# A change to a kernel

A Trainium2 kernel in raw Bass. Each change is traced through the code before it is run; then its result is given, and at the end why.

## The inputs

From the reference program:

~~~python
D_MODEL = 1024
BATCH = 1
SEQ = 512
DEPTH = 2
CHUNK = 64
Q_BLOCK = 128
N_HEADS = 8
QK_NOPE_DIM = 128
QK_ROPE_DIM = 64
V_HEAD_DIM = 128
Q_LORA_RANK = 512
KV_LORA_RANK = 256
ROPE_THETA = 10000.0
MAX_POS_OFFSET = 16384
CONV_WIDTH = 3
D_FF = ((8 * D_MODEL // 3 + 255) // 256) * 256
RMS_EPS = 1e-6
N_MLA_LAYERS = (DEPTH + 1) // 2
N_CONV_LAYERS = DEPTH // 2
MLA_IN_DIM = Q_LORA_RANK + KV_LORA_RANK + QK_ROPE_DIM
kernel_name = "hybrid_mla_shortconv_swiglu_trunk"
_drawn_inputs = setup_inputs
def setup_inputs(seed: int = 0) -> dict:
    key = jax.random.key(seed)
    ks = jax.random.split(key, 24)
    def w(k, shape, fan_in):
        return jax.random.normal(k, shape, jnp.float32) * (fan_in ** -0.5)
    def gain(k, shape):
        return 1.0 + 0.05 * jax.random.normal(k, shape, jnp.float32)
    x = jax.random.normal(ks[0], (BATCH, SEQ, D_MODEL), jnp.float32)
    offset = jax.random.randint(ks[1], (BATCH, 1), 0, MAX_POS_OFFSET, dtype=jnp.int32)
    positions = (offset + jnp.arange(SEQ, dtype=jnp.int32)[None, :]).astype(jnp.int32)
    L_a, L_b = N_MLA_LAYERS, N_CONV_LAYERS
    return {
        "x": x,
        "positions": positions,
        "mla_norm": gain(ks[2], (L_a, D_MODEL)),
        "mla_w_in": w(ks[3], (L_a, D_MODEL, MLA_IN_DIM), D_MODEL),
        "mla_g_cq": gain(ks[4], (L_a, Q_LORA_RANK)),
        "mla_g_ckv": gain(ks[5], (L_a, KV_LORA_RANK)),
        "mla_w_uq": w(ks[6], (L_a, Q_LORA_RANK, N_HEADS * (QK_NOPE_DIM + QK_ROPE_DIM)), Q_LORA_RANK),
        "mla_w_ukv": w(ks[7], (L_a, KV_LORA_RANK, N_HEADS * (QK_NOPE_DIM + V_HEAD_DIM)), KV_LORA_RANK),
        "mla_w_o": w(ks[8], (L_a, N_HEADS * V_HEAD_DIM, D_MODEL), N_HEADS * V_HEAD_DIM),
        "conv_norm": gain(ks[9], (L_b, D_MODEL)),
        "conv_w_in": w(ks[10], (L_b, D_MODEL, 3 * D_MODEL), D_MODEL),
        "conv_w": w(ks[11], (L_b, CONV_WIDTH, D_MODEL), CONV_WIDTH),
        "conv_w_out": w(ks[12], (L_b, D_MODEL, D_MODEL), D_MODEL),
        "ffn_norm": gain(ks[13], (DEPTH, D_MODEL)),
        "ffn_w_gate": w(ks[14], (DEPTH, D_MODEL, D_FF), D_MODEL),
        "ffn_w_up": w(ks[15], (DEPTH, D_MODEL, D_FF), D_MODEL),
        "ffn_w_down": w(ks[16], (DEPTH, D_FF, D_MODEL), D_FF),
        "final_norm": gain(ks[17], (D_MODEL,)),
    }
def setup_inputs(seed=0):
    import zlib
    import numpy as np
    out = dict(_drawn_inputs(seed))
    spreads = {}
    factors = {'mla_norm': 3.256,
     'mla_g_cq': 5.611,
     'mla_g_ckv': 3.639,
     'ffn_norm': 3.196,
     'conv_norm': 4.398}
    for name, (base, spread) in spreads.items():
        noise = np.random.default_rng([zlib.crc32(name.encode()), seed]).standard_normal(out[name].shape)
        drawn = base * np.exp(spread * noise) if base else spread * noise
        out[name] = __import__('jax').numpy.asarray(drawn.astype(out[name].dtype))
    for name, factor in factors.items():
        out[name] = (out[name] * factor).astype(out[name].dtype)
    return out
~~~

## The kernel

This version passes the check below. Parts that the changes do not touch are left out, as marked.

~~~python
from collections import Counter
from contextlib import ExitStack, contextmanager
import math
import numpy as np
import concourse.bass as bass
from concourse import mybir
F32 = mybir.dt.float32
F32R = mybir.dt.float32r
I32 = mybir.dt.int32
ALU = mybir.AluOpType
ACT = mybir.ActivationFunctionType
AX_X = mybir.AxisListType.X
ds = bass.ds
P = 128
SEQ = 512
TOK = SEQ // P
D = 1024
KD = D // P
HEADS, NOPE, ROPE, VDIM = 8, 128, 64, 128
QRANK, KVRANK = 512, 256
KQ, KKV = QRANK // P, KVRANK // P
D_FF = (8 * D // 3 + 255) // 256 * 256
KF = D_FF // P
CONV = 3
EPS = 1e-6
SCALE = 1.0 / math.sqrt(NOPE + ROPE)
HALF = ROPE // 2
SLOT = KD * 2 * P
# ... lines 29 to 41 left out
FREQ, SIGN, HALF_PI, HEAD_MASK = N_VEC, N_VEC + 1, N_VEC + 2, N_VEC + 3
N_COLS = N_VEC + 5
# ... lines 44 to 52 left out
K_PAIRS = KD // 2
HT = SEQ // 2
BLOCK = K_PAIRS * P
X_B11, X_B12, X_B21, X_B22, X_T1, X_T2, X_T3, X_T4, X_FORMS = range(9)
X_PAIR = X_FORMS * HT
TILE_BYTES = SEQ * 4
PHASE = 256
PLACE = 32
SUMS_AT = [0, 6 * TILE_BYTES]
FORMS_AT = 12 * TILE_BYTES + PLACE
INNER_AT = FORMS_AT + 2 * K_PAIRS * X_PAIR * 4
INNER_HI_AT = PLACE
# ... lines 65 to 70 stand in the diff
PI_BELOW = 3.1415925
# ... lines 72 to 77 stand in the diff
LATENT_BANKS, KEY_BANK, CQ_BANKS = (4, 5), 6, (1, 2, 0, 3)
W_O_BANKS, DOWN_BANKS, CONV_OUT_BANKS = ((4, 5), (2, 6)), ((4, 5), (6, 7)), ((0, 1), (2, 3))
GATE_BANK, UP_BANK = 4, 0
ROUND_USES = dict(b0=6, b1=3, b2=3, b3=3, b4=2, b5=2, b6=2, b7=4)
PROB = [[h * 1280 + x for x in (0, 128, 384, 768)] for h in range(2)]
def two_pi_parts():
    rest, parts = 2 * math.pi, []
# ... lines 85 to 90 left out
class Tally:
    def __init__(self):
        self.base, self.here, self.per, self.i = Counter(), Counter(), {}, None
    def add(self, name, k=1):
        self.here[name] += k
        return self.now(name)
    def now(self, name):
        n = self.base[name] + self.here[name]
        per = self.per.get(name, 0)
        return n if self.i is None or not per else self.i * per + n
# ... lines 101 to 115 left out
def build(nc, x, head_in, positions, weights_in, out):
    with ExitStack() as ctx:
        def sb(name, cols, dt=F32):
            return ctx.enter_context(nc.sbuf_tensor(name, [P, cols], dt))
        def sem(name):
            return ctx.enter_context(nc.semaphore(name))
# ... lines 122 to 125 left out
        vec, xT = head[:, 0:N_COLS], head[:, N_COLS:N_COLS + KD * SEQ]
        numbers = sb("numbers", 9 * TOK + 4)
        assert (nc.sbuf_base - arena_at) % PHASE == 0
        def placed(name, at, cols, dt=F32R):
            return nc.alloc_sbuf_tensor_at(name, [P, cols], dt, offset=arena_at + at)
        a_hi, a_lo = (placed(n, MIXER_IN_AT + i * KD * TILE_BYTES, KD * SEQ) for i, n in enumerate(("a_hi", "a_lo")))
        mid_hi, mid_lo = (placed(n, at, MID_TILES * SEQ) for n, at in zip(("mid_hi", "mid_lo"), MID_AT))
        oo_hi, oo_lo = (placed(n, at, HEADS * SEQ) for n, at in zip(("oo_hi", "oo_lo"), HEAD_OUT_AT))
        u_hi, u_lo = (placed(n, at, KD * SEQ) for n, at in zip(("u_hi", "u_lo"), CONV_AT))
        inner, inner_lo = placed("inner", INNER_AT, KF * SEQ, F32), placed("inner_lo", INNER_AT, KF * SEQ)
        inner_hi = placed("inner_hi", INNER_HI_AT, KF * SEQ)
        x_hi, x_lo = (placed(n, FORMS_AT + i * K_PAIRS * X_PAIR * 4, K_PAIRS * X_PAIR) for i, n in enumerate(("x_hi", "x_lo")))
# ... lines 138 to 143 stand in the diff
        block_hi, block_lo = ([t[:, i * SLOT:(i + 1) * SLOT] for t in split_slots] for i in range(2))
        w_hi, w_lo = ([t[:, PLACE // 4 + i * SLOT:PLACE // 4 + (i + 1) * SLOT] for t in split_slots] for i in range(2))
        work = sb("work", 6 * SEQ)
        cos = sb("cos", SEQ)
        rstd = sb("rstd", SEQ)
        acc = sb("acc", SEQ)
        ident, ones = sb("ident", P), sb("ones", P)
        row_max, exp_bias, row_sum, row_inv = (placed(n, SOFTMAX_AT + 32 * i, 8, F32)
                                               for i, n in enumerate(("row_max", "exp_bias", "row_sum", "row_inv")))
        (token_rms, token_sum, x_scale, x_scale2, latent_sum, latent_rms, latent_scale, query_sum, query_scale) = (
            numbers[:, k * TOK:(k + 1) * TOK] for k in range(9))
        eps, act_scratch = numbers[:, 9 * TOK:9 * TOK + 1], numbers[:, 9 * TOK + 1:9 * TOK + 2]
# ... lines 156 to 161 stand in the diff
        x_tokens = [work[:, j % 3 * D:(j % 3 + 1) * D] for j in range(TOK)]
        query_squares = [acc[:, :], sq[:, :], work[:, 3 * SEQ:4 * SEQ], work[:, 4 * SEQ:5 * SEQ]]
        def piece(t, i):
            s, c0, c1 = FIRST_PIECES[i]
            return t[s][:, c0:c1]
        def final_x(m):
            return raw[m // TOK][:, m % TOK * SEQ:(m % TOK + 1) * SEQ]
# ... lines 169 to 174 stand in the diff
        def gain(name, m):
            return vec[:, ds(m + VEC[name], 1)] if not isinstance(m, int) else vec[:, VEC[name] + m:VEC[name] + m + 1]
        SWAPPED = ((slice(0, ROPE), slice(ROPE, P)), (slice(ROPE, P), slice(0, ROPE)))
        def tap(t, m):
            return vec[:, VEC["conv_w"] + t * KD + m:VEC["conv_w"] + t * KD + m + 1]
# ... lines 180 to 191 left out
        hi_split = [sem(f"hi_split{s}") for s in range(2)]
        w_split = [sem(f"w_split{s}") for s in range(2)]
        piece_split[3], piece_split[4] = w_split
        chunk_done = [sem(f"chunk_done{s}") for s in range(2)]
        drained = [sem(f"drained{b}") for b in range(8)]
# ... lines 197 to 199 left out
        taps_started = sem("taps_started")
# ... lines 201 to 227 left out
        out_stored = sem("out_stored")
        formed = [sem(f"formed{s}") for s in range(2)]
        sums_hi = [sem(f"sums_hi{s}") for s in range(2)]
        sums_split = [sem(f"sums_split{s}") for s in range(2)]
# ... lines 232 to 237 stand in the diff
        own = sem("own")
        block = ctx.enter_context(nc.Block())
        @block.sync
        def _(sp):
            T = Tally()
            def load_x(i):
                cols = slice(N_COLS + X_PIECES[i][0] * SEQ if i else 0, N_COLS + X_PIECES[i][1] * SEQ)
                sp.dma_start(head[:, cols], head_in[:, cols]).then_inc(x_loaded[i], 16)
            def load(s, c, n=SLOT):
                wait(sp, w_split[s], T.add(f"slot{s}") - 1)
# ... lines 248 to 255 left out
            def load_piece(i):
                sl, c0, c1 = FIRST_PIECES[i]
                sp.dma_start(piece(raw, i), weights_in[sl, :, c0:c1]).then_inc(piece_loaded[i], 16)
# ... lines 259 to 293 left out
        def _(pool):
# ... lines 295 to 297 left out
            def do(instruction):
                instruction.then_inc(own, 1)
                n[0] += 1
                pool.wait_ge(own, n[0])
# ... lines 302 to 310 left out
            key, turned_key, part = tile(work, 0), tile(work, 1), tile(work, 2)
            pool.wait_ge(trig_done, 3)
            pool.wait_ge(drained[KEY_BANK], 1)
# ... lines 314 to 316 left out
            pool.tensor_tensor(turned_key, turned_key, part, ALU.add).then_inc(key_rotated, 1)
# ... lines 318 to 320 left out
            def split(s, n=SLOT):
                pool.wait_ge(hi_split[s], T.add(f"slot{s}") - 1)
                pool.tensor_tensor(w_lo[s][:, 0:n], raw[s][:, 0:n], w_hi[s][:, 0:n], ALU.subtract).then_inc(w_split[s], 1)
            T = Tally()
            T.add("slot0", 3)
            T.add("slot1", 3)
            split(0, UQ_N)
            T.add("rope")
            with T.loop(pool, PAIRS - 1, slot0=1, slot1=1, rope=1):
# ... lines 330 to 335 stand in the diff
            T = Tally()
            def open_bank(b):
                wait(pe, drained[b], T.add(f"b{b}") - 1)
            def taken(b):
                pe.wait_ge(drained[b], T.now(f"b{b}"))
            def product(o, lhs, rhs, start, stop):
                pe.matmul(o, lhs[0], rhs[0], start=start, stop=False, skip_group_check=True)
                pe.matmul(o, lhs[0], rhs[1], start=False, stop=False, skip_group_check=True)
                return pe.matmul(o, lhs[1], rhs[0], start=False, stop=stop, skip_group_check=True)
            def slot(s, c0):
# ... lines 346 to 351 left out
            def chunk(s, banks, buf, ks=range(KD), first=True, last=True, ready=None, n0=0):
                pe.wait_ge(w_split[s], T.add(f"slot{s}"))
                if first:
                    for b in banks:
                        open_bank(b)
                k_tiles(s, banks, buf, ks, first, last, ready, n0).then_inc(chunk_done[s], 1)
            def k_tiles(s, banks, buf, ks, first, last, ready=None, n0=0):
                for n, k in enumerate(ks):
                    if ready is not None and buf is X:
                        pe.wait_ge(x_split, ready + k // 2 * 2 + 1)
                    elif ready is not None:
                        pe.wait_ge(operand_ready, ready + k + 1)
                    for m, b in enumerate(banks):
                        mm = product(bank[b][:, :], slot(s, ((n0 + n) * len(banks) + m) * P), operand(buf, k),
                                     first and n == 0, last and n == len(ks) - 1)
                return mm
            def stat(b, tiles):
                if tiles:
                    pe.wait_ge(squares_added, T.add("added", tiles))
                open_bank(b)
                pe.matmul(bank[b][:, :], ones[:, :], acc[:, :], start=True, stop=True).then_inc(stat_summed, 1)
            def token_stat(b, squares):
                open_bank(b)
                for j in range(TOK):
                    mm = pe.matmul(bank[b][:, j:j + 1], squares[:, j * P:(j + 1) * P], ones[:, 0:1], start=True, stop=True)
                mm.then_inc(stat_summed, 1)
            def spread(b, diagonals):
                open_bank(b)
                for j in range(TOK):
                    pe.wait_ge(token_scales, T.add("scales"))
                    mm = pe.matmul(bank[b][:, j * P:(j + 1) * P], ones[:, :], diagonals[:, j * P:(j + 1) * P], start=True, stop=True)
# ... lines 383 to 390 left out
            for i, (k0, k1) in enumerate(((0, 1), (1, 2), (2, 4), (4, KD))):
                pe.wait_ge(piece_split[i], 1)
                mm = k_tiles(0, LATENT_BANKS, A, range(k0, k1), k0 == 0, k1 == KD, 0, n0=k0)
# ... lines 394 to 412 left out
            made = KD
            def key(s, h):
                b = K_BANKS[h]
                open_bank(b)
                for k in range(KKV):
                    mm = product(bank[b][:, :], slot(s, (k * 4 + h) * P), operand(LATENT, k), k == 0, k == KKV - 1)
# ... lines 419 to 421 left out
            def query(s, m, latents=None):
                b = Q_BANKS[m]
                open_bank(b)
                for k in range(KQ):
                    if latents is not None:
                        pe.wait_ge(drained[latents[k][0]], latents[k][1])
                    mm = product(bank[b][:, :], slot(s, (k * 3 + m) * P), operand(A, k), k == 0, k == KQ - 1)
# ... lines 429 to 472 left out
            def heads(turned, values_taken):
                for b, n in values_taken:
                    pe.wait_ge(drained[b], n)
                for h, o in enumerate(HEAD_BANKS):
# ... lines 477 to 479 left out
                    for j in range(TOK):
                        v0, p0, n = VV + (j * 2 + h) * VDIM, PT[h] + j * SEQ, SEQ - j * P
                        mm = product(bank[o][:, j * P:], tuple(t[:, v0:v0 + VDIM] for t in MID),
# ... lines 483 to 499 left out
            with T.loop(pe, PAIRS - 1, slot0=1, slot1=1, rope=1, probs=8, **ROUND_USES):
# ... lines 501 to 509 left out
                pe.wait_ge(w_split[1], T.add("slot1"))
# ... lines 511 to 517 left out
            def output(s, m, ks):
# ... lines 519 to 521 left out
                for k in ks:
                    mm = product(bank[b][:, :], slot(s, (k * 2 + m) * P), operand(HEAD_OUT, k), k == 0, k == HEADS - 1)
                return mm
            early, half = range(HEADS - 2), (HEADS - 2) // 2
            pe.wait_ge(w_split[0], T.add("slot0"))
# ... lines 527 to 530 left out
            pe.wait_ge(w_split[1], T.add("slot1"))
# ... lines 532 to 539 left out
            last_two = range(HEADS - 2, HEADS)
            output(0, 0, last_two)
            output(0, 1, last_two).then_inc(chunk_done[0], 1)
            output(1, 1, early[half:])
            output(1, 0, last_two)
# ... lines 545 to 557 stand in the diff
                for b in range(b0, b0 + 4):
                    open_bank(b)
                block_product(p, blocks, 1, X_B11, True).then_inc(product_done[1], 1)
                pe.wait_ge(sums_split[s], T.add(f"sums{s}"))
                block_product(q, block_sums, 0, X_T1, True).then_inc(product_done[5], 1)
                block_product(r, blocks, 2, X_B21, True).then_inc(product_done[2], 1)
                pe.wait_ge(product_copied, T.add("copied"))
                block_product(p, block_sums, 1, X_T2, False).then_inc(product_done[6], 1)
                pe.wait_ge(product_copied, T.add("copied"))
                block_product(q, block_sums, 2, X_B22, False).then_inc(product_done[3], 1)
                block_product(t, blocks, 3, X_T4, True)
                pe.wait_ge(product_copied, T.add("copied"))
                block_product(p, blocks, 0, X_T3, False).then_inc(chunk_done[s], 1)
            def ffn(made):
# ... lines 572 to 574 left out
                pe.wait_ge(x_split, T.add("x", 2 * K_PAIRS))
                with T.loop(pe, KF // 2 - 1, slot0=1, slot1=1, sums0=1, sums1=1, copied=6,
                            b0=1, b1=1, b2=1, b3=1, b4=1, b5=1, b6=1, b7=1):
                    winograd(0, GATE_BANK)
                    winograd(1, UP_BANK)
                with T.loop(pe, 2, slot0=3, slot1=3, b4=1, b5=1, b6=1, b7=1):
                    for c in range(6):
# ... lines 582 to 584 left out
                        else:
                            pe.wait_ge(w_split[c % 2], T.add(f"slot{c % 2}"))
                            for m, b in enumerate(banks):
                                for n, k in enumerate(ks):
                                    if c < 3 and m == 0:
                                        pe.wait_ge(operand_ready, made + k + 1)
                                    mm = product(bank[b][:, :], slot(c % 2, (n * 2 + m) * P), operand(INNER, k), False, k == KF - 1)
# ... lines 592 to 601 stand in the diff
                    chunk(s, CONV_OUT_BANKS[s], CONV_IN, ready=made)
            made += KD
            made = ffn(made)
            for j in range(TOK):
# ... lines 606 to 621 left out
        def _(act):
            T = Tally()
            def split(s, n=SLOT):
                k = T.add(f"slot{s}")
                act.wait_ge(raw_loaded[s], (k - 1) * 16)
                act.wait_ge(chunk_done[s], k - 1)
                act.activation(w_hi[s][:, 0:n], raw[s][:, 0:n], ACT.Copy).then_inc(hi_split[s], 1)
            def rms(b, width):
                act.wait_ge(stat_summed, T.add("stat"))
                act.activation(bank[b][:, :], bank[b][:, :], ACT.Sqrt, bias=eps[:, 0:1], scale=1.0 / width).then_inc(rms_done, 1)
            def token_rms_of(b, width):
                act.wait_ge(stat_summed, T.add("stat"))
                act.activation(token_rms[:, :], bank[b][:, 0:TOK], ACT.Sqrt, bias=eps[:, 0:1], scale=1.0 / width).then_inc(drained[b], 1)
            def take(dst, src, scale=1.0):
                act.activation(dst, src, ACT.Copy, scale=scale).then_inc(hi_taken, 1)
# ... lines 637 to 640 left out
            def banks_used(uses):
                for b, n in uses.items():
                    T.add(b, n)
# ... lines 644 to 793 left out
            def x_operands(k, banks, norm, split_next):
                buf, half = x_form[k % 2], X_PAIR // 2
                def part_hi(n):
                    cols = slice(k * X_PAIR + n * half, k * X_PAIR + (n + 1) * half)
# ... lines 798 to 818 left out
            def blocks_hi(s):
                k = T.add(f"slot{s}")
                act.wait_ge(formed[s], T.add(f"formed{s}"))
                act.wait_ge(chunk_done[s], k - 1)
                act.activation(block_hi[s][:, :], raw[s][:, :], ACT.Copy).then_inc(hi_split[s], 1)
            def sums_hi_of(s):
                act.activation(s_hi[s][:, :], sums, ACT.Copy).then_inc(sums_hi[s], 1)
            def copy(g, n):
                b = (GATE_BANK, UP_BANK)[g] + (n == 5)
                act.wait_ge(product_done[n], T.add(f"p{n}"))
                act.activation(copies[g][(1, 5, 6).index(n)], bank[b][:, 0:HT], ACT.Copy).then_inc(product_copied, 1)
            def copy_last(g):
                b = (GATE_BANK, UP_BANK)[g]
                act.wait_ge(drained[b + 2], T.add(f"b{b + 2}"))
                act.wait_ge(chunk_done[g], T.now(f"slot{g}"))
                act.activation(copies[g][0], bank[b][:, 0:HT], ACT.Copy).then_inc(drained[b], 1)
                T.add(f"b{b}")
# ... lines 836 to 861 left out
            def ffn(layer):
# ... lines 863 to 866 left out
                act.wait_ge(drained[1], T.add("b1"))
                for m in range(2):
                    act.activation(tile(work, 3 + m), tile(work, 3 + m), ACT.Silu).then_inc(silu_done, 1)
# ... lines 870 to 882 left out
                ready = layer * (KF - 2)
                inner_his(range(2), ready)
                copy(1, 6)
                inner_his(range(2, HELD), ready)
                copy_last(1)
                inner_his(range(HELD, 12), ready)
                split(1)
                inner_his(range(12, KF), ready)
                banks_used({f"b{b}": rest for g in (GATE_BANK, UP_BANK) for b in (g + 1, g + 3)})
# ... lines 892 to 907 stand in the diff
            act.wait_ge(token_scaled, 1)
            for j in range(TOK):
                act.wait_ge(tokens_turned, j + 1)
                act.activation(y_half(j, 1), bank[j][:, :], ACT.Copy, scale=query_scale[:, j:j + 1]).then_inc(right_ready, 1)
        @block.vector
        def _(v):
            T = Tally()
            def do(instruction):
                instruction.then_inc(step, 1)
                T.add("step")
            def settle():
                v.wait_ge(step, T.now("step"))
            def drain(b, instruction):
                instruction.then_inc(drained[b], 1)
                T.add(f"b{b}")
            def ready(instruction):
                instruction.then_inc(operand_ready, 1)
                T.add("operand")
            def all_ready():
                v.wait_ge(operand_ready, T.now("operand"))
            def landed(*banks):
                for b in banks:
                    v.wait_ge(drained[b], T.now(f"b{b}"))
            def done(s):
                v.wait_ge(chunk_done[s], T.now(f"slot{s}"))
            def split(s, n=SLOT):
                v.wait_ge(hi_split[s], T.add(f"slot{s}") - 1)
                v.tensor_tensor(w_lo[s][:, 0:n], raw[s][:, 0:n], w_hi[s][:, 0:n], ALU.subtract).then_inc(w_split[s], 1)
            def at(t, m):
                return t[:, ds(m * SEQ, SEQ)]
# ... lines 938 to 944 left out
            def clear_acc():
                wait(v, squares_added, T.now("added"))
                do(v.memset(acc[:, :], 0.0))
                settle()
# ... lines 949 to 954 left out
            def inverse_rms(b):
                v.wait_ge(rms_done, T.add("rms"))
                drain(b, v.reciprocal(rstd[:, :], bank[b][:, :]))
                landed(b)
            def scaled(m, b):
                drain(b, v.tensor_tensor(tile(work, m), bank[b][:, :], rstd[:, :], ALU.mult))
            def taken():
                v.wait_ge(hi_taken, T.add("taken"))
            def lo(dst, src, hi):
                return v.tensor_tensor(dst, src, hi, ALU.subtract)
            def rotate(dst, tmp, src, b=None):
                do(v.tensor_tensor(dst, src, cos[:, :], ALU.mult))
                for to, of in SWAPPED:
                    part = v.tensor_tensor(tmp[to, :], src[of, :], sin[of, :], ALU.mult)
# ... lines 969 to 1066 left out
            def rotary_queries():
# ... lines 1068 to 1072 left out
                for h in range(2):
                    for half in (0, ROPE):
                        own_dims, other = (slice(half + g * HALF, half + (g + 1) * HALF) for g in (h, 1 - h))
# ... lines 1076 to 1149 left out
            def add_result(b, m):
                drain(b, v.tensor_tensor(at(xT, m), bank[b][:, :], at(xT, m), ALU.add))
            def add_scaled(b, m):
                t = tile(work, b % 2)
                drain(b, v.tensor_tensor(t, bank[b][:, :], rstd[:, :], ALU.mult))
                landed(b)
                v.tensor_tensor(at(xT, m), t, at(xT, m), ALU.add).then_inc(result_added, 1)
                T.add("result")
            def added():
                v.wait_ge(result_added, T.now("result"))
# ... lines 1160 to 1164 left out
            def x_forms(k):
                buf = x_form[k % 2]
                b11, b12, b21, b22, t1, t2, t3, t4 = (buf[:, n * HT:(n + 1) * HT] for n in range(X_FORMS))
                v.wait_ge(x_scaled, T.add("scaled", 2))
                do(v.tensor_tensor(t1, b12, b11, ALU.subtract))
                do(v.tensor_tensor(t3, b22, b12, ALU.subtract))
                settle()
# ... lines 1172 to 1177 stand in the diff
                v.wait_ge(x_hi_made, T.add("x"))
                v.tensor_tensor(x_lo[:, cols], x_form[k % 2][:, own], x_hi[:, cols], ALU.subtract).then_inc(x_split, 1)
            def mixer_out(all_banks):
                for c in range(K_PAIRS):
                    banks = all_banks[c % 2]
                    done(c % 2)
                    for h, b in enumerate(banks):
                        add_result(b, 2 * c + h)
                    if c < K_PAIRS - 1:
                        split(c % 2)
                    x_rest_of(c, 0)
                    x_forms(c)
                    add_squares([tile(work, 4), tile(work, 5)])
                    if c == K_PAIRS - 1:
                        split(c % 2)
                    x_rest_of(c, 1)
            def forms(s):
                blocks = [raw[s][:, k * BLOCK:(k + 1) * BLOCK] for k in range(4)]
                s1, s2, s4 = (sums[:, k * BLOCK:(k + 1) * BLOCK] for k in range(3))
                a21, a11, a12, a22 = blocks
                v.wait_ge(raw_loaded[s], T.now(f"slot{s}") * 16)
                wait(v, sums_split[1 - s], T.now(f"sums{1 - s}"))
                do(v.tensor_tensor(s1, a21, a22, ALU.add))
                settle()
                do(v.tensor_tensor(s2, s1, a11, ALU.subtract))
                do(v.tensor_tensor(a21, a11, a21, ALU.subtract))
                settle()
                v.tensor_tensor(s4, a12, s2, ALU.subtract).then_inc(formed[s], 1)
# ... lines 1206 to 1211 stand in the diff
                forms(0)
                done(0)
                inverse_rms(4)
                scaled(3, 0)
                scaled(4, 1)
# ... lines 1217 to 1219 left out
                for b in range(2):
                    v.wait_ge(silu_done, T.add("silu"))
                    drain(2 + b, v.tensor_tensor(tile(inner, b), bank[2 + b][:, :], tile(work, 3 + b), ALU.mult))
                landed(2, 3)
            def gate_times_rms(m, banks):
                landed(*banks)
                t = tile(work, 3 + m)
                v.tensor_tensor(t, t, rstd[:, :], ALU.mult).then_inc(gate_scaled, 1)
            def top_left(g, dst):
                v.wait_ge(product_copied, T.add("copied"))
                v.wait_ge(product_done[2], T.add("p2"))
                b = (GATE_BANK, UP_BANK)[g] + 2
                drain(b, v.tensor_tensor(dst(0, 0), bank[b][:, 0:HT], copies[g][0], ALU.add))
            def top_right(g, dst):
                v.wait_ge(product_copied, T.add("copied", 2))
                v.wait_ge(product_done[3], T.add("p3"))
                b = (GATE_BANK, UP_BANK)[g] + 1
                drain(b, v.tensor_tensor(dst(0, 1), bank[b][:, 0:HT], copies[g][2], ALU.add))
            def bottom(g, dst):
                done(g)
                b = (GATE_BANK, UP_BANK)[g]
                v.wait_ge(drained[b], T.add(f"b{b}"))
                do(v.tensor_tensor(dst(1, 1), copies[g][0], copies[g][1], ALU.add))
                drain(b + 3, v.tensor_tensor(dst(1, 0), bank[b + 3][:, 0:HT], copies[g][0], ALU.add))
            def inner_product(f, m, banks):
# ... lines 1245 to 1247 left out
                v.tensor_tensor(t, t, tile(work, 3 + m), ALU.mult).then_inc(inner_ready, 1)
                T.add("inner")
            def winograd_round(f, last=False):
# ... lines 1251 to 1267 left out
                else:
                    forms(1)
                top_right(1, up_half)
                inner_product(f, 0, (UP_BANK + 1, UP_BANK + 2))
                if last:
# ... lines 1273 to 1284 stand in the diff
                    ready(lo(tile(inner_lo, m), tile(inner, m), tile(inner_hi, m)))
            def ffn(name):
                plain_round()
                with T.loop(v, KF // 2 - 2, slot0=1, slot1=1, sums0=1, sums1=1, copied=6, p2=2, p3=2, silu=2,
                            inner=2, step=8, b0=1, b1=1, b2=1, b3=1, b4=1, b5=1, b6=1, b7=1) as i:
# ... lines 1290 to 1295 left out
                def weigh(ms):
                    for m in ms:
                        v.tensor_scalar(final_x(m), tile(xT, m), gain("final_norm", m), None, ALU.mult).then_inc(weighted, 1)
                def down_round(m, last):
                    for c in range(6):
                        if c % 3 == 2:
                            pair = c // 3
                            banks, ms = DOWN_BANKS[pair], [m + (2 * pair + k) for k in range(2)]
                            v.wait_ge(tile_summed, T.add("summed"))
# ... lines 1305 to 1319 left out
                        if last and c in (2, 3):
                            v.wait_ge(w_split[c % 2], T.now(f"slot{c % 2}"))
# ... lines 1322 to 1325 left out
                if name:
                    with T.loop(v, 2, slot0=3, slot1=3, summed=2, result=4, b4=1, b5=1, b6=1, b7=1, step=4, squared=4, added=4, operand=4) as i:
                        down_round(i * 4, False)
                else:
                    down_round(0, False)
                    down_round(4, True)
# ... lines 1332 to 1371 stand in the diff
            v.reciprocal(query_scale[:, :], token_rms[:, :]).then_inc(token_scaled, 1)
            v.wait_ge(token_scaled, 1)
            for j in range(TOK):
                v.wait_ge(tokens_turned, TOK + j + 1)
                v.tensor_scalar(y_half(j, 0), bank[TOK + j][:, :], query_scale[:, j:j + 1], None, ALU.mult).then_inc(left_ready, 1)
def columns(w, cols):
    return w.reshape(-1, P, w.shape[1])[:, :, cols].transpose(1, 0, 2).reshape(P, -1)
def block_order(chunk):
    a = chunk.reshape(P, K_PAIRS, 2, 2, P)
    return np.concatenate([a[:, :, k, m].reshape(P, -1) for k, m in ((0, 1), (0, 0), (1, 0), (1, 1))], axis=1)
def weight_stream(w):
    def span(c0, n=2 * P):
        return list(range(c0, c0 + n))
# ... lines 1385 to 1391 left out
        return columns(weight, [c for at, n in parts for g in (h, h + 1) for c in span(g * sum(n for _, n in parts) + at, n)])
    queries = [pair(uq, h, ((0, NOPE), (NOPE, HALF), (NOPE + HALF, HALF))) for h in range(0, HEADS, 2)]
    latents = [pair(ukv, h, ((0, NOPE), (NOPE, VDIM))) for h in range(0, HEADS, 2)]
    for q, kv in zip(queries, latents):
        yield from (q, kv)
    for m in range(KD // 2):
        yield columns(w["mla_w_o"][0], span(m * 2 * P))
    for layer in range(2):
# ... lines 1400 to 1406 stand in the diff
            for part in ("ffn_w_gate", "ffn_w_up"):
                chunk = columns(w[part][layer], span(f * 2 * P))
                yield block_order(chunk) if f else chunk
        for m in range(KD // 2):
            for ks in DOWN_K:
                yield columns(w["ffn_w_down"][layer][ks[0] * P:(ks[-1] + 1) * P], span(m * 2 * P))
def kernel(**inputs):
# ... lines 1414 to 1417 left out
    weights = np.zeros((len(chunks), P, SLOT), np.float32)
    for c, chunk in enumerate(chunks):
# ... lines 1420 to 1439 left out
~~~

## The check

Each version is built for the chip and then run in the instruction-level simulator with its race detector on. The run must end, and the outputs must be finite and agree with the reference within bounds. A version can fail by a data race, a semaphore race, a deadlock, NaN or inf, wrong values, a read of memory that it has not written, or a refusal by the build. The simulator fills memory that was never written with NaN and refuses most reads of bytes that still belong to an earlier tile.

## Change 1, to the kernel above

~~~diff
--- before.py
+++ after.py
@@ -65,6 +65,8 @@
 HELD = 5
 MIXER_IN_AT = 2 * MID_TILES * TILE_BYTES + PLACE
 MID_AT = [i * MID_TILES * TILE_BYTES + PLACE for i in range(2)]
+TAIL_FORMS_AT = [FORMS_AT, FORMS_AT + KD * TILE_BYTES]
+MIX_AT = INNER_AT + 2 * KD * TILE_BYTES
 CONV_AT = HEAD_OUT_AT = (INNER_AT, INNER_AT + KD * TILE_BYTES)
 SIN_AT, SQ_AT, SOFTMAX_AT = (INNER_AT + (2 * KD + i) * TILE_BYTES for i in range(3))
 ARENA = INNER_AT + KF * TILE_BYTES
@@ -72,6 +74,7 @@
 ROUND = 1.5 * 2.0 ** 23
 FIRST_PIECES = ((0, 0, 256), (0, 256, 512), (0, 512, 1024), (0, 1024, 2048), (1, 0, KR_N))
 X_PIECES = ((0, 1), (1, 2), (2, 4), (4, 6), (6, KD))
+SPLITS_BETWEEN = 19
 WARM_UP = 13
 MASKED = -float(2.0 ** 93)
 Q_BANKS, K_BANKS, V_BANKS, TURNED, HEAD_BANKS = (4, 5, 6), (1, 2), (4, 5), ((7, 0, 7, 0), (7, 0, 6, 0)), (3, 7)
@@ -138,6 +141,9 @@
         s_hi, s_lo = ([placed(f"{n}{s}", SUMS_AT[s] + i * 3 * BLOCK * 4, 3 * BLOCK) for s in range(2)]
                       for i, n in enumerate(("s_hi", "s_lo")))
         x_form = [placed(f"x_form{i}", SUMS_AT[i], X_PAIR, F32) for i in range(2)]
+        conv_form = [placed(f"conv_form{i}", INNER_AT + i * X_PAIR * 4, X_PAIR, F32) for i in range(2)]
+        tail_hi, tail_lo = (placed(n, at, KD * SEQ) for n, at in zip(("tail_hi", "tail_lo"), TAIL_FORMS_AT))
+        mix = placed("mix", MIX_AT, 6 * SEQ, F32)
         sin, sq = placed("sin", SIN_AT, SEQ, F32), placed("sq", SQ_AT, SEQ, F32)
         raw = [sb(f"raw{s}", SLOT) for s in range(2)]
         split_slots = [sb(f"split{s}", 2 * SLOT + (PHASE, PLACE)[s] // 4, F32R) for s in range(2)]
@@ -156,6 +162,7 @@
         bank = [ctx.enter_context(nc.psum_tensor(f"bank{b}", [P, SEQ], F32)) for b in range(8)]
         A, MID, HEAD_OUT = (a_hi, a_lo), (mid_hi, mid_lo), (oo_hi, oo_lo)
         CONV_IN, INNER, X = (u_hi, u_lo), (inner_hi, inner_lo), (x_hi, x_lo)
+        TAIL_FORMS = (tail_hi, tail_lo)
         LATENT = tuple(t[:, CKV:CKV + KKV * SEQ] for t in HEAD_OUT)
         def tile(t, m, n=SEQ):
             return t[:, m * SEQ:m * SEQ + n]
@@ -169,6 +176,8 @@
         def y_half(j, half):
             return xT[:, j * D + half * SEQ:j * D + (half + 1) * SEQ]
         sums = work[:, 0:3 * BLOCK]
+        rstd2 = tile(work, 3)
+        mix_b, mix_y, mix_u = ([tile(mix, w + b) for b in range(2)] for w in (0, 2, 4))
         copies = [[t[:, g * HT:(g + 1) * HT] for t in (work[:, 5 * SEQ:6 * SEQ], acc, cos)] for g in range(2)]
         def gate_half(m, half):
             return work[:, (3 + m) * SEQ + half * HT:(3 + m) * SEQ + (half + 1) * HT]
@@ -232,6 +241,7 @@
         product_done = {n: sem(f"product{n}_done") for n in (1, 2, 3, 5, 6)}
         product_copied = sem("product_copied")
         x_scaled, x_formed, x_hi_made, x_split = sem("x_scaled"), sem("x_formed"), sem("x_hi_made"), sem("x_split")
+        part_summed, part_scaled, u_made = sem("part_summed"), sem("part_scaled"), sem("u_made")
         gate_scaled, result_added = sem("gate_scaled"), sem("result_added")
         inner_ready = sem("inner_ready")
         step = sem("step")
@@ -330,6 +340,22 @@
                 split(1, UKV_N)
                 pool.wait_ge(rope_ready, T.add("rope"))
                 split(0)
+            split(1)
+            T.add("slot0", SPLITS_BETWEEN)
+            T.add("slot1", SPLITS_BETWEEN)
+            def scaled(tiles, scale):
+                pool.wait_ge(part_summed, T.add("summed"))
+                for t in tiles:
+                    pool.tensor_tensor(t, t, scale, ALU.mult).then_inc(part_scaled, 1)
+            for c in range(1, 12):
+                part = c % 3
+                if part == 1 and c > 3:
+                    scaled(mix_b, rstd[:, :])
+                if part == 2 and c > 3:
+                    scaled(mix_y, rstd2)
+                if part == 0 or c == 2:
+                    T.add("summed", int(c > 2))
+                split((c + 1) % 2)
             split(1)
         @block.tensor
         def _(pe):
@@ -545,13 +571,19 @@
             output(1, 1, last_two).then_inc(chunk_done[1], 1)
             for s in range(2):
                 chunk(s, W_O_BANKS[s], HEAD_OUT)
-            def winograd(s, b0):
+            def x_block(k, form):
+                n = k * X_PAIR + form * HT
+                return tuple(t[:, n:n + HT] for t in X)
+            def conv_block(k, form):
+                buf, n = (A, form) if form < 4 else (TAIL_FORMS, form - 4)
+                return tuple(t[:, k * 2 * SEQ + n * HT:k * 2 * SEQ + (n + 1) * HT] for t in buf)
+            def winograd(s, b0, x_of=x_block):
                 p, q, r, t = b0, b0 + 1, b0 + 2, b0 + 3
                 def block_product(b, weights, block, form, start):
                     for k in range(K_PAIRS):
-                        c, n = block * BLOCK + k * P, k * X_PAIR + form * HT
-                        mm = product(bank[b][:, 0:HT], tuple(w[:, c:c + P] for w in weights),
-                                     tuple(x[:, n:n + HT] for x in X), start and k == 0, k == K_PAIRS - 1)
+                        c = block * BLOCK + k * P
+                        mm = product(bank[b][:, 0:HT], tuple(w[:, c:c + P] for w in weights), x_of(k, form),
+                                     start and k == 0, k == K_PAIRS - 1)
                     return mm
                 blocks, block_sums = (block_hi[s], block_lo[s]), (s_hi[s], s_lo[s])
                 pe.wait_ge(w_split[s], T.add(f"slot{s}"))
@@ -592,10 +624,12 @@
                                 mm.then_inc((tile_summed, chunk_done[c % 2])[m], 1)
                 return made + KF
             made = ffn(made)
-            for c in range(12):
-                chunk(c % 2, [2 * (c % 3), 2 * (c % 3) + 1], A, ready=made if c == 0 else None)
-                if c == 0:
-                    stat(6, KD)
+            chunk(0, [0, 1], A, ready=made)
+            stat(6, KD)
+            chunk(1, [2, 3], A)
+            pe.wait_ge(x_split, T.add("x", K_PAIRS))
+            for c in range(2, 12):
+                winograd(c % 2, (GATE_BANK, UP_BANK)[c % 2], conv_block)
             made += KD
             with T.loop(pe, 2, slot0=1, slot1=1, b0=1, b1=1, b2=1, b3=1):
                 for s in range(2):
@@ -892,16 +926,54 @@
                 residuals(DOWN_BANKS, 3, DOWN_AHEAD, layer == 1)
             residuals(W_O_BANKS, 1, [SLOT], norm="ffn_norm0")
             ffn(0)
-            for c in range(12):
-                if c % 3 == 2:
-                    for b in range(2):
-                        act.wait_ge(drained[4 + b], T.add(f"b{4 + b}"))
-                        act.activation(tile(work, 2 + b), tile(work, 4 + b), ACT.Copy,
-                                       scale=tap(CONV - 1, c // 3 * 2 + b)).then_inc(taps_started, 1)
-                split(c % 2)
-                if c == 0:
-                    rms(6, D)
-            banks_used(dict(b0=4, b1=4, b2=4, b3=4, b6=1))
+            def conv_scaled(k):
+                if k > 1:
+                    act.wait_ge(x_split, T.now("x") + k - 1)
+                for h in range(2):
+                    act.activation(tile(conv_form[k % 2], h), tile(xT, 2 * k + h), ACT.Copy, scale=gain("conv_norm", 2 * k + h)).then_inc(x_scaled, 1)
+                T.add("scaled", 2)
+            def conv_tail_hi(k):
+                act.wait_ge(x_formed, T.add("formed_x"))
+                act.activation(tail_hi[:, k * 2 * SEQ:(k + 1) * 2 * SEQ], conv_form[k % 2][:, 2 * SEQ:X_PAIR], ACT.Copy).then_inc(x_hi_made, 1)
+            conv_scaled(0)
+            conv_scaled(1)
+            conv_tail_hi(0)
+            conv_scaled(2)
+            conv_tail_hi(1)
+            conv_scaled(3)
+            conv_tail_hi(2)
+            conv_tail_hi(3)
+            T.add("x", K_PAIRS)
+            rms(6, D)
+            blocks_hi(0)
+            sums_hi_of(0)
+            banks_used(dict(b0=1, b1=1, b2=1, b3=1, b6=1))
+            def taps(m):
+                for b in range(2):
+                    act.wait_ge(u_made, m + b + 1)
+                    act.activation(mix_y[b], mix_u[b], ACT.Copy, scale=tap(CONV - 1, m + b)).then_inc(taps_started, 1)
+            for c in range(2, 12):
+                g, other = c % 2, 1 - c % 2
+                if c == 2:
+                    copy(g, 1)
+                    copy(g, 5)
+                if c == 11:
+                    split(other)
+                else:
+                    blocks_hi(other)
+                if c > 2:
+                    copy(g, 1)
+                if c < 11:
+                    sums_hi_of(other)
+                if c > 2:
+                    copy(g, 5)
+                if c % 3 == 0:
+                    taps(c // 3 * 2 - 2)
+                copy(g, 6)
+                copy_last(g)
+            split(1)
+            taps(KD - 2)
+            banks_used({f"b{b}": 5 for g in (GATE_BANK, UP_BANK) for b in (g + 1, g + 3)})
             residuals(CONV_OUT_BANKS, 1, [SLOT], norm="ffn_norm1")
             ffn(1)
             token_rms_of(7, D)
@@ -1172,6 +1244,19 @@
                 do(v.tensor_tensor(t2, b22, t1, ALU.subtract))
                 settle()
                 v.tensor_tensor(t4, b21, t2, ALU.subtract).then_inc(x_formed, 1)
+            def conv_forms(k):
+                b11, b12, b21, b22, t1, t2, t3, t4 = (conv_form[k % 2][:, n * HT:(n + 1) * HT] for n in range(X_FORMS))
+                v.wait_ge(x_scaled, T.add("scaled", 2))
+                do(v.tensor_tensor(t1, b12, b11, ALU.subtract))
+                do(v.tensor_tensor(t3, b22, b12, ALU.subtract))
+                settle()
+                do(v.tensor_tensor(t2, b22, t1, ALU.subtract))
+                settle()
+                v.tensor_tensor(t4, b21, t2, ALU.subtract).then_inc(x_formed, 1)
+            def conv_tail_rest(k):
+                cols = slice(k * 2 * SEQ, (k + 1) * 2 * SEQ)
+                v.wait_ge(x_hi_made, T.add("x"))
+                v.tensor_tensor(tail_lo[:, cols], conv_form[k % 2][:, 2 * SEQ:X_PAIR], tail_hi[:, cols], ALU.subtract).then_inc(x_split, 1)
             def x_rest_of(k, n):
                 half = X_PAIR // 2
                 cols, own = slice(k * X_PAIR + n * half, k * X_PAIR + (n + 1) * half), slice(n * half, (n + 1) * half)
@@ -1206,6 +1291,8 @@
             def forms_split(s):
                 v.wait_ge(hi_split[s], T.add(f"slot{s}") - 1)
                 v.tensor_tensor(block_lo[s][:, :], raw[s][:, :], block_hi[s][:, :], ALU.subtract).then_inc(w_split[s], 1)
+                sums_rest(s)
+            def sums_rest(s):
                 v.wait_ge(sums_hi[s], T.add(f"sums{s}"))
                 v.tensor_tensor(s_lo[s][:, :], sums, s_hi[s][:, :], ALU.subtract).then_inc(sums_split[s], 1)
             def plain_round():
@@ -1273,12 +1360,12 @@
                     inner_rests(range(2, HELD))
                 bottom(1, up_half)
                 inner_product(f, 1, (UP_BANK + 3,))
-            def inner_operands(f, w):
+            def inner_operands(f, tiles):
                 for b in range(2):
-                    do(v.tensor_copy(at(u_hi, f + b), tile(work, w + b)))
+                    do(v.tensor_copy(tile(u_hi, f + b), tiles[b]))
                 settle()
                 for b in range(2):
-                    ready(lo(at(u_lo, f + b), tile(work, w + b), at(u_hi, f + b)))
+                    ready(lo(tile(u_lo, f + b), tiles[b], tile(u_hi, f + b)))
             def inner_rests(ms):
                 for m in ms:
                     taken()
@@ -1332,40 +1419,78 @@
             clear_acc()
             mixer_out(W_O_BANKS)
             ffn("conv_norm")
-            for c in range(12):
-                m, part = c // 3 * 2, c % 3
-                all_ready()
-                done(c % 2)
-                if c == 0:
-                    inverse_rms(6)
-                    clear_acc()
-                B, y, u = ([tile(work, w + b) for b in range(2)] for w in (0, 2, 4))
-                if part < 2:
-                    scaled(2 * part, 2 * part)
-                    scaled(2 * part + 1, 2 * part + 1)
-                    split(c % 2)
-                if part == 1:
-                    landed(2, 3)
-                    for b in range(2):
-                        do(v.tensor_tensor(y[b], y[b], rstd[:, :], ALU.mult))
-                    settle()
-                if part < 2:
-                    continue
+            def part_corner(g, dst):
+                done(g)
+                b = (GATE_BANK, UP_BANK)[g]
+                v.wait_ge(drained[b], T.add(f"b{b}"))
+                drain(b + 3, v.tensor_tensor(dst(1, 0), bank[b + 3][:, 0:HT], copies[g][0], ALU.add))
+                v.tensor_tensor(dst(1, 1), copies[g][0], copies[g][1], ALU.add).then_inc(part_summed, 1)
+                T.add("parts")
+            def conv_product(m):
+                if m:
+                    v.wait_ge(part_scaled, 2 * m)
+                v.wait_ge(part_summed, T.now("parts"))
                 for b in range(2):
-                    drain(4 + b, v.tensor_tensor(u[b], bank[4 + b][:, :], y[b], ALU.mult))
-                landed(0, 1, 4, 5)
+                    v.tensor_tensor(mix_u[b], mix_u[b], mix_y[b], ALU.mult).then_inc(u_made, 1)
+            def conv_mix(m):
+                v.wait_ge(u_made, m + 2)
                 for b in range(2):
                     v.wait_ge(taps_started, m + b + 1)
-                    do(v.scalar_tensor_tensor(y[b][:, 1:], u[b][:, 0:SEQ - 1], tap(CONV - 2, m + b), y[b][:, 1:], ALU.mult, ALU.add))
+                    do(v.scalar_tensor_tensor(mix_y[b][:, 1:], mix_u[b][:, 0:SEQ - 1], tap(CONV - 2, m + b), mix_y[b][:, 1:], ALU.mult, ALU.add))
                 settle()
                 for b in range(2):
-                    do(v.scalar_tensor_tensor(y[b][:, 2:], u[b][:, 0:SEQ - 2], tap(CONV - 3, m + b), y[b][:, 2:], ALU.mult, ALU.add))
+                    do(v.scalar_tensor_tensor(mix_y[b][:, 2:], mix_u[b][:, 0:SEQ - 2], tap(CONV - 3, m + b), mix_y[b][:, 2:], ALU.mult, ALU.add))
                 settle()
                 for b in range(2):
-                    do(v.tensor_tensor(B[b], B[b], y[b], ALU.mult))
-                settle()
-                inner_operands(m, 0)
-                split(c % 2)
+                    do(v.tensor_tensor(mix_b[b], mix_b[b], mix_y[b], ALU.mult))
+                settle()
+                inner_operands(m, mix_b)
+                all_ready()
+            forms(0)
+            conv_forms(0)
+            conv_forms(1)
+            conv_tail_rest(0)
+            conv_forms(2)
+            conv_tail_rest(1)
+            conv_forms(3)
+            conv_tail_rest(2)
+            conv_tail_rest(3)
+            done(0)
+            inverse_rms(6)
+            do(v.tensor_tensor(rstd2, rstd[:, :], rstd[:, :], ALU.mult))
+            for b in range(2):
+                drain(b, v.tensor_tensor(mix_b[b], bank[b][:, :], rstd[:, :], ALU.mult))
+            T.add("slot0")
+            sums_rest(0)
+            forms(1)
+            done(1)
+            settle()
+            for b in range(2):
+                drain(2 + b, v.tensor_tensor(mix_y[b], bank[2 + b][:, :], rstd2, ALU.mult))
+            landed(0, 1, 2, 3)
+            for c in range(2, 12):
+                g, m, part = c % 2, c // 3 * 2, c % 3
+                tiles = (mix_b, mix_y, mix_u)[part]
+                def dst(row, half):
+                    return tiles[row][:, half * HT:(half + 1) * HT]
+                T.add(f"slot{1 - g}")
+                if c < 11:
+                    sums_rest(1 - g)
+                if c < 10 and part == 0:
+                    forms(g)
+                if part == 0:
+                    conv_mix(m - 2)
+                top_left(g, dst)
+                if c < 10 and part != 0:
+                    forms(g)
+                top_right(g, dst)
+                part_corner(g, dst)
+                if part == 2:
+                    conv_product(m)
+            T.add("slot1")
+            conv_mix(KD - 2)
+            clear_acc()
+            mixer_out(CONV_OUT_BANKS)
             mixer_out(CONV_OUT_BANKS)
             ffn(None)
             v.wait_ge(drained[7], T.add("b7"))
@@ -1400,7 +1525,8 @@
         if layer == 1:
             for m in range(KD // 2):
                 for part in range(3):
-                    yield columns(w["conv_w_in"][0], span(part * D + m * 2 * P))
+                    chunk = columns(w["conv_w_in"][0], span(part * D + m * 2 * P))
+                    yield block_order(chunk) if m * 3 + part > 1 else chunk
             for m in range(KD // 2):
                 yield columns(w["conv_w_out"][0], span(m * 2 * P))
         for f in range(KF // 2):
~~~

### Trace

1. Hunks in order.
   - Constants `TAIL_FORMS_AT`, `MIX_AT` and `SPLITS_BETWEEN = 19`.
   - Arena views `conv_form` (INNER_AT), `tail_hi/lo` (FORMS_AT) and `mix` (6 tiles at INNER_AT + 16).
   - `TAIL_FORMS`; `rstd2` is work tile 3; `mix_b/y/u`.
   - Semaphores `part_summed`, `part_scaled`, `u_made`.
   - Pool: takes the splits of chunks 2 to 11 and of the first two output chunks, and scales `mix_b`/`mix_y`.
   - PE: `winograd` gets `x_of`; conv chunks 0 and 1 stay plain, chunks 2 to 11 use banks 4-7 and 0-3.
   - ACT: `conv_scaled`, `conv_tail_hi`, `taps`, and a loop of block casts and copies.
   - Vector: `conv_forms`, `conv_tail_rest`, `sums_rest` (factored out), `inner_operands` takes tiles, a new conv body, and the tail of calls before `ffn(None)`.
   - Stream: `block_order` from the third conv chunk on.

2. Arena. KF = 2816/128 = 22. FORMS_AT is tile 12 (+32 B). X_PAIR*4 is 9216 B, or 4.5 tiles, so the forms take 36 tiles and INNER_AT is tile 48. `tail_hi/lo` take tiles 12 to 28. `conv_form` takes 48 to 57, which covers `u_hi` and one tile of `u_lo`. `mix` takes 64 to 70, which is exactly the arena end, 48 + 22. First `u_hi` write: `conv_mix(0)` at trip 3, after `conv_tail_rest(3)` on the same engine, whose `x_hi_made` wait also covers ACT's reads. MID_TILES is left out, so the place of `a_hi` cannot be checked.

3. Is 19 right? Between the Pool's W_O splits and conv chunks 0/1, each slot carries one more W_O chunk, 11 gate/up chunks, 6 down chunks and one conv chunk, 19 in all. The Pool then splits slot 0 for chunk 2 at c=1, and so on to c=11 (slot 0, first output chunk), then `split(1)`. The counts agree.

4. What does the Pool write for block chunks? ACT's `blocks_hi` writes `block_hi[s]`, columns 0 to 2047 of `split_slots[s]`. The Pool's `split` is `pool.tensor_tensor(w_lo[s][:, 0:n], raw[s][:, 0:n], w_hi[s][:, 0:n], ALU.subtract)`, and `w_hi` starts at `PLACE // 4` = 8. So column j gets raw[j] - hi[j+8], stored at 2056+j, while PE's winograd reads `block_lo` from column 2048. For chunks 2 to 11 the low part is therefore the difference of unrelated weights, of full weight size. Vector's `forms_split` used the `block_*` views for this. The bytes read were written earlier (column 2048 onward lies in the last `w_hi` write), and `hi_split`, `w_split` and `chunk_done` order the accesses. The result is finite but wrong; nothing stops here.

5. Can ACT overwrite `copies[g]` before `part_corner` reads it, now that `drain(b + 3, ...)` precedes the (1,1) add? PE may open the four banks for chunk c+2 before that add. ACT however runs `copy_last` of trip c+1 before any copy of trip c+2, and it waits on `drained[b + 2]`, raised by Vector's `top_left` of trip c+1, after the add of trip c. For c+2 = 11, ACT passes `copy_last(0)` of trip 10, behind Vector's trip 9. That order holds for every trip.

6. Pool scaling. `part_summed` is 1 after trip 2 and 2 after trip 3. The Pool adds 1 at c=3 and waits for 2 at c=4 (mix_b), then 3 at c=5 (mix_y). Each scaling gives 2 increments, so `part_scaled >= 2*m` with m = 2, 4, 6 needs 4, 8, 12, which are supplied. The first pair is scaled by Vector itself with rstd and rstd2. `part_summed` sits on the last of four Vector writes; Vector is one strict FIFO queue.

7. Progress in the loop. In trip 3 Vector does `sums_rest(0)` (ACT supplied `sums_hi[0]` after `blocks_hi(0)`), then `forms(1)`, which needs chunk 5's load, gated by the Pool's `w_split[1]` for chunk 3. Then `conv_mix(0)` waits on `taps_started` from ACT's trip 3, whose `copy(1, 5)` needs `sums_split[1]`, given in trip 2. No cycle. A middle trip, 6, has the same shape; trip 11 skips the forms and sums on both sides. `copy`'s counts of `copied` are four per chunk on PE and Vector alike for the copies other than the last.
   - Correction: `copy` runs three times a chunk; PE adds 3 and Vector adds 1 + 2. They still agree.

8. Tail of the vector program. The new lines end in `clear_acc()`, then `mixer_out(CONV_OUT_BANKS)`, and the context line `mixer_out(CONV_OUT_BANKS)` follows again before `ffn(None)`. Does anything feed two calls? PE's conv output loop has two trips of `for s in range(2)`: four chunks. The stream yields four `conv_w_out` chunks. ACT calls `residuals(CONV_OUT_BANKS, 1, [SLOT], norm="ffn_norm1")` once. One `mixer_out` has K_PAIRS = 4 passes and uses up all four.

9. The first call by hand. c=0: `done(0)`, drains of banks 0 and 1, `split(0)` (output chunk 2). c=1: `split(1)` (output chunk 3). c=2: `split(0)` (plain gate chunk). c=3: `split(1)` (plain up chunk). All x operands are split, so PE can run the plain round.

10. The second call, c=0. `done(0)` waits for the plain gate chunk, which PE can finish into banks 0 and 1. `add_result` then adds that raw gate product to xT tiles 0 and 1. Next `split(0)` waits for `hi_split[0]` of the following slot-0 chunk. That chunk is the f=1 gate chunk in block order, cast by ACT's `blocks_hi(0)`, whose first wait is `act.wait_ge(formed[s], ...)`. `formed[0]` is raised only by Vector's `forms(0)`, which is in `plain_round`, after this call. Vector waits for ACT and ACT for Vector.

11. Could the left-out ACT lines in `ffn` supply `hi_split[0]` otherwise? If they did, `x_rest_of(0, 0)` would wait on `x_hi_made` beyond what the single `residuals` call produces, and `x_forms` on `x_scaled` likewise. No printed line produces a second set, so the stall remains.

12. Weighing. The duplicated `mixer_out` closes a wait cycle on every schedule, before any output is stored. The misaligned low parts of step 4 would give wrong values, but only in a run that ends. No race was found before the stall, though the left-out `residuals` lines leave ACT's first `conv_form` writes against the down reads of `inner_lo` unchecked. The forecast is a hang with Vector at the second `mixer_out`.

Verdict before the run: it deadlocks (chance of passing: 2 in 100).

### Result

The version deadlocked.

~~~text
DeadlockException: Deadlock detected!
simulate(): machine quiescent with 11 timeline(s) still parked — deadlock:
  Core 0: ACT waits for DVE, DVE waits for ACT.
  The program has branches, so an instruction said to be still to come may never run.
  Core 0: ACT is stuck at I-4732 (EventSemaphore, just before kernel.py:857): formed0 (Sem178) is 15 and must be >= 16. DVE I-6473 (TensorTensor, kernel.py:1290) would add 1, but comes 54 instructions after I-6382, where DVE is stuck; 1 more instruction would add to it.
  Core 0: DVE is stuck at I-6382 (TensorTensor, kernel.py:1007): hi_split0 (Sem127) is 33 and must be >= 34. ACT I-4733 (Activation, kernel.py:857) would add 1, but comes 1 instruction after I-4732, where ACT is stuck; 8 more instructions would add to it.
  Core 0: PL is stuck at I-6849 (EventSemaphore, just after kernel.py:333): barrier_Pool_Activation_PE_DVE_SP_gather (Sem96) is 0 and must be >= 4. SP I-6846 (Drain, just after kernel.py:301) would add 1, but comes 34 instructi
~~~

## Trying a fix

Step 10 found it: DVE, at `hi_split0` 33 of 34, is in the second `mixer_out`; ACT needs `formed0` 16 and has 15. One call must go. Step 4's fault comes next: the Pool must split chunks 2 to 11 through `block_hi`/`block_lo`.

~~~diff
--- before.py
+++ after.py
@@ -356,5 +356,10 @@
                 if part == 0 or c == 2:
                     T.add("summed", int(c > 2))
-                split((c + 1) % 2)
+                if c < 11:
+                    s = (c + 1) % 2
+                    pool.wait_ge(hi_split[s], T.add(f"slot{s}") - 1)
+                    pool.tensor_tensor(block_lo[s][:, :], raw[s][:, :], block_hi[s][:, :], ALU.subtract).then_inc(w_split[s], 1)
+                else:
+                    split(0)
             split(1)
         @block.tensor
@@ -1492,5 +1497,4 @@
             clear_acc()
             mixer_out(CONV_OUT_BANKS)
-            mixer_out(CONV_OUT_BANKS)
             ffn(None)
             v.wait_ge(drained[7], T.add("b7"))
~~~

With one call, Vector goes on to `plain_round`, whose `forms(0)` raises `formed[0]` to 16. The Pool keeps its waits and counts, so ten block chunks get matching low parts and the two output chunks stay plain. The risks are a race hidden in left-out lines, chiefly around the first `conv_form` writes, and a wrong value that the stall kept from being compared. The printed counts agree, so a pass is more likely than not. Chance of passing: 83 in 100.

The patched version passed the check.

The run confirms that the stall is gone and that the outputs agree with the reference; the patched version was not run on a chip. The patch cures the fault and keeps the whole change. It adds no wait: the Pool still makes the ten block splits. Both hunks ran together, so the run does not show what the misaligned low parts alone would have done.

## Why change 1 failed

A wait cannot be met by an increment that sits behind it on a cycle of waits; this comes from the code and the message. Before the change one `mixer_out(CONV_OUT_BANKS)` matched the four `conv_w_out` chunks and the one `residuals` call. Deleting the extra call removes the cycle itself. A chip would hang too, since the same semaphore waits cannot be satisfied; the debugging page of the Trainium skill names an unsatisfiable set of waits as a cause of hangs.

The second fault has its own rule: the low part has to be taken and stored through the same view as the high part that TensorE reads beside it. Before the change the conv chunks were plain and used the `w_*` views throughout, and the FFN's block chunks were split by Vector's `forms_split` through the `block_*` views. Semaphores order such accesses but do not check that their columns match.

The trace in hindsight. The verdict of a deadlock was right. Steps 8 to 10 decided it.

Step 2 is false: "X_PAIR*4 is 9216 B, or 4.5 tiles". `X_FORMS` is the last of `range(9)`, so 8; a pair is 8192 B, 4 tiles. The forms take 32 tiles, not 36; `INNER_AT` is tile 44, not 48; `conv_form` takes 44 to 52, exactly `u_hi` and none of `u_lo`; `mix` takes 60 to 66.

Step 4's second fault is real in the code, though no run reached a comparison of its values. The patched version does not have it. Step 11 and the last step's `residuals` doubt rested on left-out lines; the message confirms step 11's stall, and the patched version passed with no race reported at the first `conv_form` writes.

To carry over. When a loop body is replaced next to a kept call, count the calls of each consumer against the chunks streamed and the single `residuals` call on the other engine; one call too many takes the next phase's chunk and may wait for work placed behind it. When a split moves to another engine, check also that it uses the views that the matmuls read.
